# A change to a kernel

A Trainium2 kernel in Tile for eight cores. Each change is traced through the code before it is run; then its result is given, and at the end why.

## The inputs

From the reference program:

~~~python
D_MODEL = 2048
BATCH = 1
SEQ = 512
DEPTH = 1
CHUNK = 64
PLE_DIM = 256
EPS = 1e-6
RET_HEADS = 8
RET_HEAD_DIM = 128
RET_WIDTH = RET_HEADS * RET_HEAD_DIM
ROPE_THETA = 10000.0
SSM_WIDTH = 1024
SSM_GROUP_SIZE = 16
SSM_GROUPS = SSM_WIDTH // SSM_GROUP_SIZE
SSM_STATE = 64
DT_MIN = 1e-3
DT_MAX = 1e-1
IN_COLS = 4 * RET_WIDTH + SSM_WIDTH
N_EXPERT_GROUPS = 4
EXPERTS_PER_GROUP = 8
N_EXPERTS = N_EXPERT_GROUPS * EXPERTS_PER_GROUP
TOP_K_INNER = 2
D_EXPERT = 512
MOE_BLOCK = 128
kernel_name = 'hybrid_retention_s5_hmoe_block'
~~~

## The kernel

This version passes the check below. Parts that the changes do not touch are left out, as marked.

~~~python
import numpy as np
import concourse.bass as bass
from concourse import mybir
F32, F16, BF16 = mybir.dt.float32, mybir.dt.float16, mybir.dt.bfloat16
AF = mybir.ActivationFunctionType
OP = mybir.AluOpType
A8 = ("core_a", "core_b", "hbm")
GROUPS = [list(range(8))]
EPS = 1e-6
def input_shard_spec():
    return {
        "ret_gn_w": (None, A8),
        "ssm_lam_re": (None, A8, None),
        "ssm_lam_im": (None, A8, None),
        "ssm_log_dt": (None, A8),
        "ssm_b_re": (None, A8, None, None),
        "ssm_b_im": (None, A8, None, None),
        "ssm_c_re": (None, A8, None, None),
        "ssm_c_im": (None, A8, None, None),
        "ssm_d": (None, A8),
        "w_glu": (None, None, A8),
        "w_branch_a": (None, None, A8),
        "w_branch_b": (None, None, A8),
        "w_out": (None, None, A8),
        "w_router_group": (None, A8, None),
        "w_router_expert": (None, A8, None),
        "w_ple_gate": (None, None, A8),
        "w_ple": (None, None, A8),
        "norm_f": (A8,),
    }
def _consts():
    f = np.float32
    t = np.arange(512, dtype=f)
    inv = (f(10000.0) ** (-np.arange(64, dtype=f) / f(64))).astype(f)
    ang = (t[:, None] * inv[None, :]).astype(f)
    c, s = np.cos(ang).astype(f).T, np.sin(ang).astype(f).T
    cos = np.concatenate([c, c], 0)
    sin = np.concatenate([s, -s], 0)
    decay = np.tile(np.log1p(-np.exp2(-5.0 - np.arange(8)))[:, None], (1, 128)).astype(f)
    trig = np.concatenate([cos, sin], 1) * f(128 ** -0.25)
    eye = np.eye(128, dtype=f)
    p = np.arange(128)
    iota = np.tile(np.arange(64, dtype=f), (128, 1))
    par = np.stack([((p // 16) % 2 == g).astype(f) for g in range(2)], 1)
    tri = (p[:, None] < p[None, :]).astype(f)
    k4 = np.zeros((4, 132), f)
    for m in range(4):
        for k in range(9):
            k4[m, 4 * k + m] = k
        k4[m, 64 + m] = 1
        k4[m, 96 + m] = 0.5
        k4[m, 100 + m::4] = 1
    k4w = np.zeros((128, 132), f)
    k4w[64:68] = k4
    psel = (p[:, None] // 2 == p[None, :] % 64).astype(f)
    c16 = np.concatenate([eye, tri, np.ones((128, 128), f), iota, par, k4w, psel, (p[:, None] % 64).astype(f)], 1)
    sel = np.zeros((8, 4, 8, 128), f)
    for k in range(8):
        for m in range(4):
            sel[k, m, k, 32 * m:32 * m + 32] = 1
    return trig, decay, c16, sel.reshape(32, 1024)
def kernel(tc, ins, outs, dbg=False):
    nc = tc.nc
    V, S, G, PE, SY = nc.vector, nc.scalar, nc.gpsimd, nc.tensor, nc.sync
    trig_np, decay_np, c16_np, sel_np = _consts()
    dram = lambda a, n: nc.inline_tensor(a, name=n)
    trig_d, decay_d = dram(trig_np, "k_trig"), dram(decay_np, "k_decay")
    sel_d = dram(sel_np.astype(np.float16), "k_sel")
    c16_d = dram(c16_np.astype(np.float16), "k_h")
    F32R, I32 = mybir.dt.float32r, mybir.dt.int32
    AX = mybir.AxisListType.X
    def dump(name, ap, shape, dtype):
        if dbg:
            t = nc.dram_tensor("dbg_" + name, shape, dtype)
            G.dma_start(t[tuple(slice(None) for _ in shape)], ap)
    x_in = ins["x"][0]
    win = ins["w_in"][0]
# ... lines 78 to 80 left out
    pid_v = V.partition_id()
    from contextlib import ExitStack
    es = ExitStack()
    cpool = es.enter_context(tc.sbuf_pool(name="const", bufs=1))
    M = es.enter_context(tc.sbuf_pool(name="map", bufs=1))
    ps = es.enter_context(tc.psum_pool(name="ps", bufs=8))
    def psum(shape, dtype=F32):
        nbank[0] = (nbank[0] + 1) % 8
        return pbank(nbank[0], shape, dtype)
    nbank = [7]
    def at(kb, name, shape, dtype=F32, bufs=1):
        return M.tile(list(shape), dtype, name=name, tag=name, bufs=bufs, offset=int(kb * 1024))
    class Region:
        def __init__(self, spans):
            self.spans = [[int(a * 1024), int(b * 1024)] for a, b in spans]
            self.n = 0
        def tile(self, shape, dtype=F32):
            sz = int(np.prod(shape[1:])) * (2 if dtype in (F16, BF16) else 4)
            sz = (sz + 31) // 32 * 32
            for s in self.spans:
                if s[1] - s[0] >= sz:
                    o = s[0]
                    s[0] += sz
                    self.n += 1
                    return M.tile(list(shape), dtype, name="s%d" % self.n, offset=o)
            raise ValueError("region full")
    ctile = lambda name, shape, dtype=F32: cpool.tile(list(shape), dtype, name=name)
    ET = mybir.EngineType
    ms = tc.manual_schedule(engines={ET.PE, ET.Activation, ET.DVE, ET.Pool, ET.SP})
    ms.__enter__()
    def allgather(dst, src, pattern):
        with tc.collective(replica_groups=GROUPS, shared_outs=[dst], sems=1) as cc:
            inc = cc.remote_dma_broadcast_einops(dst, src, remote_sem=cc.sems[0], repeat=pattern)
            cc.wait_inc(cc.sems[0], inc, acquire=[dst])
    def alltoall(dst, src, pattern):
        with tc.collective(replica_groups=GROUPS, shared_outs=[dst], sems=1) as cc:
            inc = cc.remote_dma_broadcast_einops(dst, src, remote_sem=cc.sems[0], rearrange=pattern)
            cc.wait_inc(cc.sems[0], inc, acquire=[dst])
    def gather_block(dsts, stream=None):
        with tc.collective(replica_groups=GROUPS, shared_outs=dsts, sems=len(dsts), stream=stream) as cc:
            cc.wait_entry_barrier(synchronizes=dsts)
        return cc
    def open_block(dsts, stream):
        cm = tc.collective(replica_groups=GROUPS, shared_outs=dsts, sems=len(dsts), stream=stream)
        return cm, cm.__enter__()
    def pbank(b, shape, dtype=F32):
        return ps.tile(shape, dtype, name="pb%d" % b, tag="pb%d" % b, bufs=1)
    def send(cc, k, dst, src, pattern, a2a=False):
        inc = cc.remote_dma_broadcast_einops(dst, src, remote_sem=cc.sems[k], **({"rearrange": pattern} if a2a else {"repeat": pattern}))
        cc.wait_inc(cc.sems[k], inc, acquire=[dst])
    def t2(name):
        return M.tile([128, 512], F32, name=name, tag="t2", bufs=3, offset=176 * 1024)
    c16 = ctile("c16", [128, 711], F16)
    SY.dma_start(out=c16[:], in_=c16_d[:, :])
    nrow = ctile("nrow", [48, 128], BF16)
    xt = at(0, "xt", [128, 4, 2048], BF16)
    ident16, tri16, ones16 = (c16[:, 128 * i:128 * i + 128] for i in range(3))
    iota, par = c16[:, 384:448], c16[:, 448:450]
    reg = Region([(132.5, 151), (196, 202)])
    st = reg.tile
    R4 = slice(64, 68)
    lam = st([128, 2, 128], BF16)
    ldt = st([128, 2], BF16)
    k4t = st([128, 132])
    selt = at(128, "selt", [32, 1024], F16)
# ... lines 146 to 148 left out
    S.dma_start(out=ldt[R4, :], in_=ins["ssm_log_dt"][0].rearrange("(m g) -> m g", g=2))
    S.dma_start(out=lam[R4, 0, :], in_=ins["ssm_lam_re"][0].rearrange("(m g) p -> m (g p)", g=2))
    SY.dma_start(out=lam[R4, 1, :], in_=ins["ssm_lam_im"][0].rearrange("(m g) p -> m (g p)", g=2))
    S.dma_start(out=nrow[0:16, :], in_=ins["norm_mix"][0].rearrange("(k p) -> k p", p=128))
    xown = at(104, "xown", [128, 1024], BF16)
    SY.dma_start(out=xown[:], in_=x_in[bass.ds(pid * 64, 64), :].rearrange("j (h c) -> (j h) c", h=2))
    for r, s in enumerate(("re", "im")):
        G.dma_start(out=braw[:, r], in_=ins["ssm_b_" + s][0].rearrange("(m g) p c -> (g p) m c", g=2))
    for r, s in enumerate(("re", "im")):
        G.dma_start(out=craw[:, r], in_=ins["ssm_c_" + s][0].rearrange("g c p -> (g c) p"))
    G.dma_start(out=dgn[:, 0:1], in_=ins["ssm_d"][0].rearrange("(p o) -> p o", o=1))
    G.dma_start(out=dgn[:, 1:2], in_=ins["ret_gn_w"][0].rearrange("(p o) -> p o", o=1))
    winr = [at(48 + 8 * j, "winr%d" % j, [128, 16, 128], F32R) for j in range(3)]
    wvg = at(72, "wvg", [128, 16, 256], F32R)
    trig = at(182, "trig", [128, 2, 512])
    lands = {}
    def load_x(q):
        for h in range(2 * q, 2 * q + 2):
            SY.dma_start(out=xt[:, :, 256 * h:256 * h + 256],
                         in_=x_in[:, 256 * h:256 * h + 256].rearrange("(i p) c -> p i c", p=128))
    def load_w(j):
        lands[j] = at({4: 88, 0: 92, 1: 96, 2: 188, 3: 192}[j], "land%d" % j, [128, 16, 128], BF16)
        SY.dma_start(out=lands[j][:], in_=win[:, bass.ds(pid * 128 + 1024 * j, 128)].rearrange("(k p) c -> p k c", p=128))
    wdst = {4: winr[0][:], 0: winr[1][:], 1: winr[2][:], 2: wvg[:, :, 0:128], 3: wvg[:, :, 128:256]}
    def conv(j, eng):
        (eng.copy if eng is S else eng.tensor_copy)(wdst[j], lands[j][:])
    load_x(0)
    load_x(1)
    load_x(2)
    load_x(3)
    SY.dma_start(out=selt[:], in_=sel_d[:, :])
# ... lines 180 to 186 left out
    def load_w2(s, h):
        SY.dma_start(out=w2[:, 8 * h:8 * h + 8, 256 * s:256 * s + 256],
                     in_=wm[1024 * h:1024 * h + 1024, bass.ds(pid * 256 + 2048 * s, 256)].rearrange("(k p) c -> p k c", p=128))
# ... lines 190 to 196 left out
    G.memset(mhalf[:], -0.5)
    def rsqrt(dst, ss, n, name, mul=None):
        v = ctile(name, [128, n])
        G.tensor_scalar(v[:], ss, 1.0 / 2048, EPS, OP.mult, OP.add)
        G.tensor_tensor(dst, v[:], mhalf[:, 0:n], OP.pow)
        if mul is not None:
            G.tensor_scalar(dst, dst, mul, None, OP.mult)
    TWO_PI, INV = 6.2831845, float(np.float32(1.0 / (2 * np.pi)))
    MAGIC = 12582912.0
    def frac_steps(out_ap, in_ap, tmp_ap):
        yield V.tensor_scalar(tmp_ap, in_ap, MAGIC, MAGIC, OP.add, OP.subtract)
        yield V.tensor_tensor(out_ap, in_ap, tmp_ap, OP.subtract)
        yield V.tensor_scalar(out_ap, out_ap, 0.5, -0.5, OP.min, OP.max)
    def cosarg_steps(out_ap, f_ap, tmp_ap):
        yield V.tensor_scalar(tmp_ap, f_ap, 0.25, 1.0, OP.is_gt, OP.mult)
        yield V.scalar_tensor_tensor(out_ap, f_ap, 0.25, tmp_ap, OP.add, OP.subtract)
    def chain(*gens):
        for g in gens:
            yield from g
    def interleave(*gens):
        gens = list(gens)
        while gens:
            for g in list(gens):
                if next(g, "end") == "end":
                    gens.remove(g)
    hT = at(16, "hT", [128, 16, 512], F32R)
    tps = {}
    def transpose_x(q):
        for k2 in (2 * q, 2 * q + 1):
            tps[k2] = tp = psum([128, 2, 512], BF16)
            for kk in range(2):
                kc = 2 * k2 + kk
                for i in range(4):
                    PE.transpose(tp[:, kk, 128 * i:128 * i + 128], xt[:, i, 128 * kc:128 * kc + 128], identb[:])
    def evac_x(q, acts):
        for k2 in (2 * q, 2 * q + 1):
            for kk in range(2):
                kc = 2 * k2 + kk
                if kc - 4 * q in acts:
                    S.activation(hT[:, kc, :], tps[k2][:, kk, :], AF.Copy, scale=nw[:, 0, kc:kc + 1])
                else:
                    V.tensor_scalar(hT[:, kc, :], tps[k2][:, kk, :], nw[:, 0, kc:kc + 1], None, OP.mult)
# ... lines 239 to 277 left out
    AB = s4t[R4, 13:15, :]
# ... lines 279 to 334 left out
    PQ = at(116, "PQ", [32, 4, 128])
# ... lines 336 to 359 left out
    for k4 in range(4):
        S.copy(Wc[:, 2 * k4:2 * k4 + 2].rearrange("p k r c -> p k (r c)"), wps[k4][:])
    def proj(j):
        t = psum([128, 512])
        for k in range(16):
            PE.matmul(t[:], winr[j][:, k, :], hT[:, k, :], start=(k == 0), stop=(k == 15))
        return t
    lst = psum([128, 4, 36])
    for a, src in enumerate((lamk[0:36, 0, :], lamk[0:36, 1, :], mag[0:36, :], tk[0:36, 1, :])):
# ... lines 369 to 380 left out
    tb1 = s5b[:, 2048:3072].rearrange("p (k c) -> p k c", k=8)
    bb = lambda r: bT[:, r, :].unsqueeze(1).to_broadcast([128, 8, 128])
    G.tensor_tensor(tb_[:, 0:8], Wc[:, :, 1, :], bb(1), OP.mult)
    G.tensor_tensor(tb1, Wc[:, :, 1, :], bb(0), OP.mult)
    m64 = lambda i: s5b[:, i:i + 256].rearrange("p (m n) -> p m n", m=4)
    an, ant = m64(3584), m64(3840)
    rc, rsn = m64(3072), m64(3328)
    V.tensor_tensor(ta[:, 0:8], Wc[:, :, 0, :], bb(0), OP.mult)
    V.tensor_tensor(an, iota.unsqueeze(1).to_broadcast([128, 4, 64]),
                    ls[:, 3, 8, :].unsqueeze(2).to_broadcast([128, 4, 64]), OP.mult)
    for _ in chain(frac_steps(an, an, ant), cosarg_steps(rc, an, ant)):
        pass
    conv(0, S)
    SY.dma_start(out=trig[:], in_=trig_d[:, :].rearrange("p (a t) -> p a t", a=2))
    decay = ctile("decay", [128, 1])
    SY.dma_start(out=decay[:], in_=decay_d[bass.ds(pid, 1), :].rearrange("o p -> p o"))
    for s in range(2):
        for h in range(2):
            load_w2(s, h)
    S.activation(rsn, an, AF.Sin, scale=TWO_PI)
    S.activation(rc, rc, AF.Sin, scale=TWO_PI)
    S.activation(ctile("warm", [1, 1])[:], mhalf[0:1, 0:1], AF.Tanh)
    rbp = psum([128, 512])
    for i in range(4):
        PE.matmul(rbp[:, 128 * i:128 * i + 128], rs[:, i:i + 1].to_broadcast([128, 128]), identf, start=True, stop=True)
    rbc = at(167, "rbc", [128, 512])
    S.copy(rbc[:], rbp[:])
    conv(1, S)
    u16 = at(169, "u16", [128, 64, 8], F16)
# ... lines 410 to 414 left out
    wbu = s5b[:, 3584:3840].rearrange("p (r c) -> p r c", r=2)
    v4 = lambda ap: ap.rearrange("p (m c) -> p m c", m=4)
    bxm = lambda r: bx[:, r].rearrange("p m g c -> p m (g c)")
    wsb = lambda r: ws[:, r, :].unsqueeze(2).to_broadcast([128, 4, 32])
    V.tensor_tensor(u16[:].rearrange("p n l -> p (n l)"), pu[:], rbc[:], OP.mult)
    V.tensor_tensor(Bk[:, 1], ta[:, 0:8], tb1, OP.add)
# ... lines 421 to 427 left out
    rho = st([128, 4, 64])
    G.tensor_copy(rho[:], ls[:, 2, 8, :].unsqueeze(2).to_broadcast([128, 4, 64]))
    G.memset(rho[:, :, 0:1], 0.0)
    sv = st([128, 2, 4, 64], F16)
    G.memset(sv[:, :, :, 0:1], 0.0)
    r64 = lambda a: s5b[:, a:a + 512].rearrange("p (r m n) -> p r m n", r=2, m=4)
    inr, z, zs = r64(0), r64(512), r64(1024)
    def rope_parts(pt):
        a, b = t2("ra"), t2("rb")
        V.tensor_tensor(a[:], pt[:], trig[:, 0, :], OP.mult)
        V.tensor_tensor(b[0:64, :], pt[64:128, :], trig[64:128, 1, :], OP.mult)
        V.tensor_tensor(b[64:128, :], pt[0:64, :], trig[0:64, 1, :], OP.mult)
        return a, b
    for m in range(4):
        pin = psum([128, 2, 64])
        for r in range(2):
            for l in range(8):
                PE.matmul(pin[:, r, :], Bk[32 * m:32 * m + 32, r, 7 - l, :], ul[32 * m:32 * m + 32, l, :],
                          start=(l == 0), stop=(l == 7))
        S.copy(inr[:, :, m, :], pin[:])
    conv(2, S)
    conv(3, S)
    pk = proj(2)
    Ck = at(160, "Ck", [128, 2, 9, 128], F16)
    v9 = lambda ap: ap.rearrange("p k (m c) -> p k m c", m=4)
    lk = lambda a: ls[:, a, 0:9, :].unsqueeze(3).to_broadcast([128, 9, 4, 32])
    ct9 = lambda r: v4(cT[:, r]).unsqueeze(1).to_broadcast([128, 9, 4, 32])
    tb1 = at(118, "tb1", [128, 9, 128])
    tc1 = at(122.5, "tc1", [128, 9, 128])
    G.tensor_tensor(v9(tb1[:]), ct9(1), lk(0), OP.mult)
    G.tensor_tensor(v9(tc1[:]), ct9(0), lk(1), OP.mult)
    G.tensor_tensor(v9(ta), ct9(0), lk(0), OP.mult)
    G.tensor_tensor(v9(tb_), ct9(1), lk(1), OP.mult)
    G.tensor_tensor(Ck[:, 1], tb1[:], tc1[:], OP.subtract)
# ... lines 462 to 464 left out
    maskT = at(186, "maskT", [128, 512])
    G.iota(maskT[:], [[1, 512]], base=0, channel_multiplier=-1, allow_small_or_imprecise_dtypes=True)
    za, zb, zc, zd = m64(2048), m64(2304), m64(2560), m64(2816)
    V.tensor_tensor(za, inr[:, 0], rc, OP.mult)
# ... lines 469 to 471 left out
    V.tensor_tensor(zd, inr[:, 0], rsn, OP.mult)
    fl = lambda ap: ap.rearrange("p m n -> p (m n)")
    V.tensor_tensor_scan(fl(zs[:, 0]), fl(rho[:]), fl(z[:, 0]), 0.0, OP.mult, OP.add)
    V.tensor_tensor(z[:, 1], zc, zd, OP.subtract)
    V.tensor_tensor_scan(fl(zs[:, 1]), fl(rho[:]), fl(z[:, 1]), 0.0, OP.mult, OP.add)
    lo = slice(0, 63)
    V.tensor_tensor(za[:, :, lo], zs[:, 0, :, lo], rc[:, :, lo], OP.mult)
    V.tensor_tensor(zb[:, :, lo], zs[:, 1, :, lo], rsn[:, :, lo], OP.mult)
    V.tensor_tensor(zc[:, :, lo], zs[:, 1, :, lo], rc[:, :, lo], OP.mult)
    V.tensor_tensor(sv[:, 0, :, 1:64], za[:, :, lo], zb[:, :, lo], OP.subtract)
    V.tensor_tensor(zd[:, :, lo], zs[:, 0, :, lo], rsn[:, :, lo], OP.mult)
    V.tensor_tensor(sv[:, 1, :, 1:64], zc[:, :, lo], zd[:, :, lo], OP.add)
    V.tensor_tensor(trig[:], trig[:], rbc[:].unsqueeze(1).to_broadcast([128, 2, 512]), OP.mult)
    qa, qb = rope_parts(pq)
    sg = at(170, "sg", [128, 4, 128])
    cvs = {}
    def conv_m(ct, eng):
        cvs[ct] = M.tile([128, 16, 128], F32R, name="cv", tag="cv", bufs=2, offset=48 * 1024)
        (eng.copy if eng is S else eng.tensor_copy)(cvs[ct][:], w2[:, :, 128 * ct:128 * ct + 128])
    slots = [(188, 8)] + [(k, k + 8) for k in (132, 100, 116, 16, 32)] + [(0, 80), (151, 159), (100, 108), (188, 8), (132, 140), (116, 124)]
    ew = [[[], [], []] for _ in range(4)]
    queued = []
    depth = [4]
    def bulk(out_ap, in_ap):
        if len(queued) >= depth[0]:
            SY.keepalive_nop([SY.lower_ap(queued[-depth[0]])])
        SY.dma_start(out=out_ap, in_=in_ap)
        queued.append(out_ap)
    def load_chunk(n, h):
        e, a = n // 3, n % 3
        src = ins[("w_exp_gate", "w_exp_up", "w_exp_down")[a]][0, bass.ds(pid * 4 + e, 1)].rearrange("o r f -> (o r) f")
        off = slots[n][h // 4] + 2 * (h % 4)
        t_ = at(off, "ew%d_%d" % (n, h), [128, 1, 1024] if a == 2 else [128, 2, 512], BF16)
        if a == 2:
            f, c = h // 2, h % 2
            bulk(t_[:], src[128 * f:128 * f + 128, 1024 * c:1024 * c + 1024].rearrange("(k p) f -> p k f", p=128))
        else:
            bulk(t_[:], src[256 * h:256 * h + 256, :].rearrange("(k p) f -> p k f", p=128))
        ew[e][a].append(t_)
    def load_upto(m):
        for c in range(len(queued), m):
            load_chunk(order[c // 8], c % 8)
    def hold(ap):
        SY.keepalive_nop([SY.lower_ap(ap)])
# ... lines 516 to 520 left out
    SY.dma_start(out=nrow[16:32, :], in_=ins["norm_ffn"][0].rearrange("(k p) -> k p", p=128))
    SY.dma_start(out=nrow[32:48, :], in_=ins["norm_ple"][0].rearrange("(k p) -> k p", p=128))
    SY.dma_start(out=wglu[:], in_=ins["w_glu"][0].rearrange("(k p) c -> p k c", p=128))
    SY.dma_start(out=wba[:], in_=ins["w_branch_a"][0].rearrange("(k p) c -> p k c", p=128))
    SY.dma_start(out=wbb[:], in_=ins["w_branch_b"][0].rearrange("(k p) c -> p k c", p=128))
    SY.dma_start(out=wple[:], in_=ins["w_ple"][0].rearrange("(k p) c -> p k c", p=128))
    load_upto(4)
    nwo = ctile("nwo", [128, 2, 2])
    def vg_mm(i):
        pvg = psum([128, 2, 128])
        for k in range(16):
            PE.matmul(pvg[:].rearrange("p a c -> p (a c)"), hT[:, k, 128 * i:128 * i + 128], wvg[:, k, :], start=(k == 0), stop=(k == 15))
        return pvg
    def vg_out(i, pvg):
        S.activation(v32[:, i, :], pvg[:, 0, :], AF.Copy, scale=rs[:, i:i + 1])
        th = M.tile([128, 128], F32, name="th", tag="th", bufs=2, offset=172 * 1024)
        S.activation(th[:], pvg[:, 1, :], AF.Tanh, scale=rsh[:, i:i + 1])
        V.scalar_tensor_tensor(sg[:, i, :], th[:], 1.0, pvg[:, 1, :], OP.add, OP.mult)
# ... lines 539 to 560 left out
    py = psum([128, 8, 64])
# ... lines 562 to 592 left out
    SY.dma_start(out=wout[:], in_=ins["w_out"][0].rearrange("(k p) c -> p k c", p=128))
    load_upto(8)
    gt = at(64, "gt", [128, 4, 512])
    def gate_mm(ct):
        t = psum([128, 512])
        for k in range(16):
            PE.matmul(t[:], cvs[ct][:, k, :], hT[:, k, :], start=(k == 0), stop=(k == 15))
        return t
    def gate_out(ct, t):
        V.tensor_tensor(gt[:, ct, :], t[:], rbc[:], OP.mult)
        S.activation(gt[:, ct, :], gt[:, ct, :], AF.Tanh, scale=0.5)
# ... lines 604 to 625 left out
    v2k = ctile("v2k", [128, 4])
    V.tensor_scalar(v2k[:].unsqueeze(2), mv[:, :, 1:2], 2048.0, None, OP.mult)
    rsqrt(rg[:], v2k[:], 4, "nt2")
    gate_out(1, g1)
# ... lines 630 to 651 left out
    wr16 = at(148, "wr16", [128, 2, 36], BF16)
    wr = at(148.25, "wr", [128, 2, 36])
    rowv = at(199, "rowv", [1, 292], BF16)
    brt = at(149, "brt", [128, 292])
    nfb = brt[:, 36:292]
    SY.dma_start(out=wr16[:, :, 0:4], in_=ins["w_router_group"][0].rearrange("(k p) c -> p k c", p=128))
    SY.dma_start(out=wr16[:, :, 4:36], in_=ins["w_router_expert"][0].rearrange("(k p) c -> p k c", p=128))
    SY.dma_start(out=rowv[:, 0:4], in_=ins["b_router_group"][:, :])
    SY.dma_start(out=rowv[:, 4:36], in_=ins["b_router_expert"][:, :])
    SY.dma_start(out=rowv[:, 36:292], in_=ins["norm_f"].rearrange("(o d) -> o d", o=1))
    pin_ = at(200, "pin", [128, 4, 256], BF16)
    SY.dma_start(out=pin_[:], in_=ins["p"][0, 0].rearrange("(i p) c -> p i c", p=128))
    load_upto(21)
    hold(yrs[:])
    load_upto(28)
    nwp2 = psum([128, 48], BF16)
    PE.transpose(nwp2[:], nrow[:], identb[0:48, 0:48])
    pbr = psum([128, 292])
    PE.matmul(pbr[:], ones16[0:1, :], rowv[:], start=True, stop=True)
    V.tensor_copy(nw[:, 1:3, :].rearrange("p a k -> p (a k)"), nwp2[:, 16:48])
    S.copy(brt[:], pbr[:])
    V.tensor_copy(nwo[:], nw[:, 1:3, bass.ds(pid_v * 2, 2)])
    V.tensor_scalar(nwo[:, 1, :], nwo[:, 1, :], 2.0 ** -8, None, OP.mult)
    V.tensor_tensor(wr[:], wr16[:], nwo[:, 0, :].unsqueeze(2).to_broadcast([128, 2, 36]), OP.mult)
    mgs = at(169, "mgs", [128, 2, 512], F16)
    mga = at(48, "mga", [128, 2, 8, 512], F16)
    def ple_in():
# ... lines 679 to 685 left out
        for i in range(4):
# ... lines 687 to 689 left out
            S.activation(pw[:, i, :], t[:], AF.Copy, scale=0.5)
        return pw
    cc2 = gather_block([mga[:, 0], mga[:, 1]])
    for ct in range(2):
        pb = psum([128, 512])
        for r in range(8):
            PE.matmul(pb[:], wbb[:, r, 128 * ct:128 * ct + 128], ag2a[:, r, :], start=(r == 0), stop=(r == 7))
        m2 = gt[:, 2 + ct, :]
        V.scalar_tensor_tensor(m2, m2, 1.0, pb[:], OP.add, OP.mult)
        pa = psum([128, 512])
        for r in range(8):
            PE.matmul(pa[:], wba[:, r, 128 * ct:128 * ct + 128], yra[:, r, :], start=(r == 0), stop=(r == 7))
        m1 = t2("m1")
        V.scalar_tensor_tensor(m1[:], gt[:, ct, :], 1.0, pa[:], OP.add, OP.mult)
        V.scalar_tensor_tensor(mgs[:, ct, :], m2, 0.25, m1[:], OP.mult, OP.add)
        send(cc2, ct, mga[:, ct], mgs[:, ct, :], "R p t -> S p R t")
        hold(mgs[:, ct, :])
        load_upto((30, 42)[ct])
    depth[0] = 5
    selw = at(184, "selw", [128, 2048], F16)
    selv = selw[:].rearrange("p (e s) -> p e s", e=32)
    io = at(178, "io", [128, 2, 64])
    G.tensor_scalar(io[:, 0], iota, 2.0, -64.0, OP.mult, OP.add)
    G.tensor_tensor(io[:, 1], io[:, 0], io[:, 0], OP.mult)
    G.tensor_scalar(io[:, 1], io[:, 1], -0.25, None, OP.mult)
    G.memset(selw[96:128], 0.0)
    G.tensor_copy(selv[96:97], io[96:97, 1].unsqueeze(1).to_broadcast([1, 32, 64]))
    idq = lambda r: ident16[r, r].unsqueeze(2).to_broadcast([32, 32, 64])
    qr_ = [slice(32 * n, 32 * n + 32) for n in range(4)]
    S.mul(selv[qr_[0]], idq(qr_[0]), -1.0)
    V.tensor_tensor(selv[qr_[1]], idq(qr_[1]), io[qr_[1], 0].unsqueeze(1).to_broadcast([32, 32, 64]), OP.mult)
    S.copy(selv[qr_[2]], idq(qr_[2]))
    x2t = [at(k, "x2t%d" % k, [128, 2, 256]) for k in (96, 182)]
    x2 = lambda i: x2t[i // 2][:, i % 2, :]
    x2s = at(180, "x2s", [128, 4, 256], F16)
    x2T = at(167, "x2T", [128, 2, 4, 128])
    plog = at(150.25, "plog", [128, 4, 37])
    x2h = [at(k, "x2h%d" % k, [128, 2, 8, 256], F16) for k in (64, 88)]
    x2a = lambda i, r, c: x2h[i // 2][:, i % 2, r, c:c + 128]
    junk = at(175.625, "junk", [128, 256], BF16)
    plogA = at(171, "plogA", [128, 8, 148])
    cmp_, ccp = open_block([plogA[:], x2h[0][:], x2h[1][:]], "p")
    pxs = [psum([128, 256]) for _ in range(4)]
    pl = psum([128, 4, 36])
    def out_mm(ct, i):
        for r in range(8):
            PE.matmul(pxs[i][:], mga[:, ct, r, 128 * i:128 * i + 128], wout[:, 2 * r + ct, :],
                      start=(ct == 0 and r == 0), stop=(ct == 1 and r == 7))
    def x2_tr(i):
        tp = psum([128, 2, 128])
        for k in range(2):
            PE.transpose(tp[:, k, :], x2(i)[:, 128 * k:128 * k + 128], identf)
        S.copy(x2T[:, :, i, :], tp[:])
        S.activation(junk[:], x2(i), AF.Square, accum_out=plog[:, i, 36:37])
    def x2_log(i):
        for k in range(2):
            PE.matmul(pl[:, i, :], x2T[:, k, i, :], wr[:, k, :], start=(k == 0), stop=(k == 1))
    for i in range(4):
        out_mm(0, i)
    for i in range(4):
        out_mm(1, i)
        V.scalar_tensor_tensor(x2(i), pxs[i][:], 0.5, xo[:, i, :], OP.mult, OP.add)
        V.tensor_scalar(x2s[:, i, :], x2(i), 0.0625, None, OP.mult)
        if i >= 1:
            x2_tr(i - 1)
# ... lines 755 to 762 left out
    for _ in range(6):
        PE.matmul(warm[:], identf, identf, start=True, stop=True)
    send(ccp, 0, plogA[:], plog[:].rearrange("p i c -> p (i c)"), "R p f -> S p R f")
    for h in range(2):
# ... lines 767 to 775 left out
    lgs = rt.tile([128, 4, 36])
# ... lines 777 to 779 left out
    lg = rt.tile([128, 4, 36])
# ... lines 781 to 789 left out
    el = rt.tile([128, 4, 32])
# ... lines 791 to 795 left out
    mka = rt.tile([128, 4, 2, 32])
# ... lines 797 to 800 left out
    for i in range(4):
        for j in range(i + 1):
            PE.matmul(pp[:, i, :], tri16 if j == i else ones16, mk[:, j, :], start=(j == 0), stop=(j == i))
    pc = psum([128, 32])
    for j in range(4):
# ... lines 806 to 808 left out
    posa = rt.tile([128, 4, 32])
    V.scalar_tensor_tensor(posa[:], pp[:], 1.0, mk[:], OP.add, OP.mult)
    pos = ctile("pos", [128, 4, 4], F16)
    V.tensor_scalar(pos[:], posa[:, :, bass.ds(pid_v * 4, 4)], 1.0, None, OP.subtract)
    oh = at(167, "oh", [128, 16, 64], F16)
    for i in range(4):
        oi = oh[:, 4 * i:4 * i + 4, :]
        V.tensor_tensor(oi, iota.unsqueeze(1).to_broadcast([128, 4, 64]), pos[:, i, :].unsqueeze(2).to_broadcast([128, 4, 64]), OP.is_equal)
        V.tensor_scalar(oi, oi, r2x[:, i:i + 1], None, OP.mult)
    left = ctile("left", [1, 33], I32)
    V.tensor_reduce(left[:, 32:33], pc[0:1, :], axis=AX, op=OP.max)
    V.tensor_scalar(left[:, 32:33], left[:, 32:33], 64, None, OP.subtract)
    V.tensor_scalar(left[:, 0:32], pc[0:1, :], 64.0, None, OP.subtract)
    hg = at(48, "hg", [128, 16, 256], F16)
    ph = [psum([128, 2, 256]) for _ in range(8)]
    def disp(i, ks):
        for kc in ks:
            PE.matmul(ph[kc // 2][:, kc % 2, :], x2a(i, kc // 2, 128 * (kc % 2)),
                      oh[:, 4 * i:4 * i + 4, :].rearrange("p e s -> p (e s)"), start=(i == 0 and kc % 2 == 0), stop=(i == 3), skip_group_check=True)
    disp(0, range(16))
    disp(1, range(16))
    for ks in (range(0, 8), range(8, 12), range(12, 16)):
        disp(2, ks)
        disp(3, ks)
        for kc in ks:
            if (kc // 2) % 2:
                S.activation(hg[:, kc, :], ph[kc // 2][:, kc % 2, :], AF.Copy, scale=nw[:, 1, kc:kc + 1])
            else:
                V.tensor_scalar(hg[:, kc, :], ph[kc // 2][:, kc % 2, :], nw[:, 1, kc:kc + 1], None, OP.mult)
    dl, tl, wa = ctile("dl", [128, 4]), ctile("tl", [128, 4]), ctile("wa", [128, 4, 2])
    def weights(dst, tmp):
        V.tensor_reduce(gs[:], ge[:], axis=AX, op=OP.add)
        V.reciprocal(gw[:], gs[:])
        V.tensor_tensor(dl[:].unsqueeze(2), m8[:, :, 0:1], m8[:, :, 1:2], OP.subtract)
        S.activation(tl[:], dl[:], AF.Tanh, scale=0.5)
        V.tensor_scalar(wa[:, :, 0:1], tl[:].unsqueeze(2), 0.5, 0.5, OP.mult, OP.add)
        V.tensor_scalar(wa[:, :, 1:2], tl[:].unsqueeze(2), -0.5, 0.5, OP.mult, OP.add)
        V.tensor_tensor(wa[:], wa[:], bc(gw[:], 2), OP.mult)
        V.tensor_tensor(tmp, mka[:], wa[:].unsqueeze(3).to_broadcast([128, 4, 2, 32]), OP.mult)
        V.tensor_tensor(dst, tmp[:, :, 0, :], tmp[:, :, 1, :], OP.add)
    def overflow(e, wgt):
        po, wt = at(172, "po", [128, 4]), at(172.125, "wt", [128, 4])
        V.tensor_scalar(po[:].unsqueeze(2), posa[:, :, bass.ds(e, 1)], 1.0, None, OP.subtract)
        V.tensor_copy(wt[:].unsqueeze(2), wgt[:, :, bass.ds(e, 1)])
        so = at(174, "so", [128, 4, 64], F16)
        oo = at(174.5, "oo", [128, 4, 64], F16)
        for i in range(4):
            V.tensor_scalar(so[:, i, :], iota, po[:, i:i + 1], wt[:, i:i + 1], OP.is_equal, OP.mult)
            V.tensor_scalar(oo[:, i, :], iota, po[:, i:i + 1], r2x[:, i:i + 1], OP.is_equal, OP.mult)
        ho = at(98, "ho", [128, 16, 64], F16)
        for k2 in range(2):
            t = psum([128, 8, 64])
            for kk in range(8):
                kc = 8 * k2 + kk
                for i in range(4):
                    PE.matmul(t[:, kk, :], x2a(i, kc // 2, 128 * (kc % 2)), oo[:, i, :],
                              start=(i == 0), stop=(i == 3))
            V.tensor_tensor(ho[:, 8 * k2:8 * k2 + 8, :], t[:], nw[:, 1, 8 * k2:8 * k2 + 8].unsqueeze(2).to_broadcast([128, 8, 64]), OP.mult)
        acts = []
        for n in ("w_exp_gate", "w_exp_up"):
            wsrc = ins[n][0, bass.ds(e, 1)].rearrange("o (k p) f -> p (o k) f", p=128)
            ts = []
            for h in range(2):
                wt_ = M.tile([128, 8, 512], BF16, name="wo_", tag="wo_", bufs=1, offset=56 * 1024)
                SY.dma_start(out=wt_[:], in_=wsrc[:, 8 * h:8 * h + 8, :])
                t = psum([128, 4, 64])
                for f in range(4):
                    for k in range(8):
                        PE.matmul(t[:, f, :], wt_[:, k, 128 * f:128 * f + 128], ho[:, 8 * h + k, :], start=(k == 0), stop=(k == 7))
                ts.append(t)
            g = M.tile([128, 4, 64], F32, name="go_", tag="go_", bufs=2, offset=178 * 1024 + 2048)
            V.tensor_copy(g[:], ts[0][:])
            V.tensor_tensor(g[:], g[:], ts[1][:], OP.add)
            acts.append(g)
        th = at(171, "tho", [128, 4, 64])
        S.activation(th[:], acts[0][:], AF.Tanh, scale=0.5)
        V.scalar_tensor_tensor(th[:], th[:], 1.0, acts[0][:], OP.add, OP.mult)
        ao = at(175, "ao", [128, 4, 64], BF16)
        V.scalar_tensor_tensor(ao[:], th[:], 0.5, acts[1][:], OP.mult, OP.mult)
        wd = M.tile([128, 4, 256], BF16, name="wd_", tag="wd_", bufs=1, offset=56 * 1024)
        SY.dma_start(out=wd[:], in_=ins["w_exp_down"][0, bass.ds(e, 1)][:, :, bass.ds(pid * 256, 256)].rearrange("o (k p) d -> p (o k) d", p=128))
        t = psum([64, 256])
        for f in range(4):
            PE.matmul(t[:], ao[:, f, :], wd[:, f, :], start=(f == 0), stop=(f == 3))
        yo_ = at(175.5, "yo_", [64, 256], BF16)
        V.tensor_copy(yo_[:], t[:])
        ts_ = psum([64, 4, 128], F16)
        for i in range(4):
            PE.transpose(ts_[:, i, :], so[:, i, :], ident16)
        st_ = at(173, "st_", [64, 4, 128], F16)
        V.tensor_copy(st_[:], ts_[:])
        for i in range(4):
            t = psum([128, 256])
            PE.matmul(t[:], st_[:, i, :], yo_[:], start=True, stop=True)
            V.tensor_tensor(x2(i), x2(i), t[:], OP.add)
    over = nc.values_load(left[0:1, 32:33], min_val=-64, max_val=448)
    with tc.If(over > 0):
        wgt, wtmp = at(176.5, "wgt", [128, 4, 32], F16), at(169, "wtmp", [128, 4, 2, 32])
        weights(wgt[:], wtmp[:])
        warm_up = psum([128, 128])
        for _ in range(56):
            PE.matmul(warm_up[:], ident16, ident16, start=True, stop=True)
        keep = at(176, "keep", [128, 4, 32])
        V.tensor_copy(keep[:], posa[:])
        with tc.For_i(0, 7):
            more = nc.values_load(left[0:1, 32:33], min_val=-512, max_val=448)
            with tc.If(more > 0):
                V.tensor_scalar(posa[:], posa[:], 64.0, None, OP.subtract)
                with tc.For_i(0, 32) as e:
                    n_e = nc.values_load(left[0:1, bass.ds(e, 1)], min_val=-512, max_val=448)
                    with tc.If(n_e > 0):
                        overflow(e, wgt)
                V.tensor_scalar(left[:], left[:], 64, None, OP.subtract)
        V.tensor_copy(posa[:], keep[:])
    pw16 = at(169, "pw16", [128, 4, 4, 32], F16)
    weights(pw16[:, :, 2], mka[:])
    V.memset(pw16[:, :, 3], 0.0)
    V.memset(pw16[:, :, 3, 0:1], 1.0)
    V.tensor_scalar(posa[:], posa[:], 65.0, -33.0, OP.min, OP.add)
    V.tensor_tensor(pw16[:, :, 0], posa[:], posa[:], OP.mult)
    V.tensor_copy(pw16[:, :, 1], posa[:])
    ev = [0]
    def evac(dst, src):
        ev[0] += 1
        if ev[0] % 2:
            V.tensor_copy(dst, src)
        else:
            S.copy(dst, src)
    swT = at(56, "swT", [128, 16, 512], F16)
    pwT = at(170, "pwT", [128, 4, 128], F16)
    def sw_tr():
        t = psum([128, 4, 128], F16)
        for i in range(4):
            PE.transpose(t[:, i, :], pw16[:, i].rearrange("p a e -> p (a e)"), ident16)
        V.tensor_copy(pwT[:], t[:])
    def sw_build():
        for c in range(16):
            b = psum([128, 512])
            PE.matmul(b[:], selw[:, 128 * c:128 * c + 128], pwT[:].rearrange("p i t -> p (i t)"), start=True, stop=True)
            if c % 2:
                S.activation(swT[:, c, :], b[:], AF.Relu)
            else:
                V.tensor_scalar(swT[:, c, :], b[:], 0.0, None, OP.max)
    Y = at(88, "Y", [128, 2, 2048], BF16)
    recv = at(32.5, "recv", [128, 2, 8, 256], BF16)
    def gate_mm2(e):
        t = psum([128, 2, 4, 64])
        for a in range(2):
            for k in range(16):
                for f in range(4):
                    PE.matmul(t[:, a, f, :], ew[e][a][k // 2][:, k % 2, 128 * f:128 * f + 128], hg[:, k, 64 * e:64 * e + 64],
                              start=(a == 0 and k == 0 and f == 0), stop=(k == 15), skip_group_check=True)
        return t
    def gate_act(t):
        gx = M.tile([128, 4, 64], F32, name="gx", tag="gx", bufs=2, offset=173 * 1024)
        S.activation(gx[:], t[:, 0], AF.Tanh, scale=0.5)
        V.scalar_tensor_tensor(gx[:], gx[:], 1.0, t[:, 0], OP.add, OP.mult)
        a2 = M.tile([128, 4, 64], BF16, name="a2", tag="a2", bufs=4, offset=175 * 1024)
        V.scalar_tensor_tensor(a2[:], gx[:], 0.5, t[:, 1], OP.mult, OP.mult)
        return a2
    def down(q, a2s):
        yb = [psum([128, 512]) for c in range(4)]
        for f in range(4):
            for c in range(4):
                for b in range(2):
                    PE.matmul(yb[c][64 * b:64 * b + 64, :], a2s[b][:, f, :], ew[2 * q + b][2][2 * f + c // 2][:, 0, 512 * (c % 2):512 * (c % 2) + 512],
                              start=(f == 0), stop=(f == 3), skip_group_check=True)
        for c in range(4):
            evac(Y[:, q, 512 * c:512 * c + 512], yb[c][:])
    px3 = {}
    def x3_mm(i, q, rs_=range(8)):
        if q == 0:
            px3[i] = psum([128, 256])
        for r in rs_:
            PE.matmul(px3[i][:], swT[:, 2 * r + q, 128 * i:128 * i + 128], recv[:, q, r, :],
                      start=(q == 0 and r == 0), stop=(q == 1 and r == 7))
    t0 = gate_mm2(0)
    a0 = gate_act(t0)
    load_upto(80)
    sw_tr()
    t1 = gate_mm2(1)
    a1 = gate_act(t1)
    sw_build()
    cma, cca = open_block([recv[:, q] for q in range(2)], "a")
    down(0, (a0, a1))
    load_upto(96)
    wpg = at(72, "wpg", [128, 16, 256], BF16)
    send(cca, 0, recv[:, 0], Y[:, 0].rearrange("p (s d) -> p s d", s=8), "R p S d -> S p R d", a2a=True)
    cma.__exit__(None, None, None)
    t2_ = gate_mm2(2)
    a2_ = gate_act(t2_)
    t3 = gate_mm2(3)
    x3_mm(0, 0)
    x3_mm(1, 0)
    a3 = gate_act(t3)
    down(1, (a2_, a3))
    send(cca, 1, recv[:, 1], Y[:, 1].rearrange("p (s d) -> p s d", s=8), "R p S d -> S p R d", a2a=True)
    hold(Y[:, 1])
    for k in range(4):
        SY.dma_start(out=wpg[:, 4 * k:4 * k + 4, :], in_=ins["w_ple_gate"][0, 512 * k:512 * k + 512, :].rearrange("(k p) c -> p k c", p=128))
    for i in range(2, 4):
        x3_mm(i, 0)
    x3 = at(104, "x3", [128, 4, 256])
    x3s = at(178, "x3s", [128, 4, 129])
    x3h = lambda i, a, b: x3s[:, i, 0:128].bitcast(F16)[:, a:b]
    x3a = at(0, "x3a", [128, 4, 8, 129])
    fin = at(150.875, "fin", [128, 4, 8, 129])
# ... lines 1016 to 1018 left out
    def x3_sum(i, rs_=range(8)):
        x3_mm(i, 1, rs_)
        V.tensor_tensor(x3[:, i, :], px3[i][:], x2(i), OP.add)
        jk = M.tile([128, 256], F32, name="jk", tag="jk", bufs=2, offset=100 * 1024)
        S.activation(jk[:], x3[:, i, :], AF.Square, scale=2.0 ** -12.5, accum_out=x3s[:, i, 128:129])
    def x3_tr(i):
        tp = psum([128, 2, 128])
        for k in range(2):
            PE.transpose(tp[:, k, :], x3[:, i, 128 * k:128 * k + 128], identf)
        V.tensor_tensor(x3h(i, 0, 256).rearrange("p (k t) -> p k t", k=2), tp[:], nwo[:, 1, :].unsqueeze(2).to_broadcast([128, 2, 128]), OP.mult)
    ss3, rs3 = ctile("ss3", [128, 4]), ctile("rs3", [128, 4])
    ss4, rs4 = ctile("ss4", [128, 4]), ctile("rs4", [128, 4])
    ob = at(116, "ob", [128, 4, 2048], BF16)
    def ple_mm(i):
        t = psum([128, 256])
        for k in range(16):
            PE.matmul(t[:], x3a[:, i, k // 2, 64 * (k % 2):64 * (k % 2) + 64].bitcast(F16), wpg[:, k, :], start=(k == 0), stop=(k == 15))
        return t
    def inv_rms(dst, ss, name, c):
        v = ctile(name, [128, 1])
        G.tensor_scalar(v[:], ss, c * 2048 * EPS, None, OP.add)
        G.tensor_tensor(dst, v[:], mhalf[:, 0:1], OP.pow)
    def ple_scale(i):
        V.tensor_reduce(ss3[:, i:i + 1], x3a[:, i, :, 128:129].rearrange("p r o -> p (r o)"), axis=AX, op=OP.add)
        inv_rms(rs3[:, i:i + 1], ss3[:, i:i + 1], "nt4%d" % i, 2.0 ** -25)
    def ple_out(i, t):
        tg_ = M.tile([128, 256], F32, name="tg_", tag="tg_", bufs=2, offset=108 * 1024)
        S.activation(tg_[:], t[:], AF.Tanh, scale=rs3[:, i:i + 1])
        V.scalar_tensor_tensor(tg_[:], tg_[:], 1.0, pw[:, i, :], OP.add, OP.mult)
        V.tensor_tensor(tg_[:], tg_[:], x3[:, i, :], OP.add)
        jk2 = M.tile([128, 256], F32, name="jk2", tag="jk2", bufs=2, offset=110 * 1024)
        S.activation(jk2[:], tg_[:], AF.Square, scale=2.0 ** -5.5, accum_out=ogs[:, i, 128:129])
        V.tensor_tensor(ogs[:, i, 0:128].bitcast(BF16), tg_[:], nfb, OP.mult)
        send(ccc, i, fin[:, i], ogs[:, i, :], "R p f -> S p R f")
    def final_sum(i):
        V.tensor_reduce(ss4[:, i:i + 1], fin[:, i, :, 128:129].rearrange("p r o -> p (r o)"), axis=AX, op=OP.add)
        inv_rms(rs4[:, i:i + 1], ss4[:, i:i + 1], "nt5%d" % i, 2.0 ** -11)
    def final_out(i):
        V.tensor_scalar(ob[:, i, :].rearrange("p (r d) -> p r d", r=8), fin[:, i, :, 0:128].bitcast(BF16), rs4[:, i:i + 1], None, OP.mult)
        SY.dma_start(out=out[128 * i:128 * i + 128, :], in_=ob[:, i, :])
    def x3_send(i):
        send(ccb, i, x3a[:, i], x3s[:, i, :], "R p f -> S p R f")
# ... lines 1061 to 1086 left out
    final_out(0)
    final_sum(1)
    ple_out(3, p3)
    final_out(1)
    final_sum(2)
    final_out(2)
    final_sum(3)
    final_out(3)
    dump("x3", x3[:], [128, 4, 256], F32)
    ms.__exit__(None, None, None)
    es.close()
    return None
~~~

## The check

Each version is built for the chip and then run in the instruction-level simulator with its race detector on. The run must end, and the outputs must be finite and agree with the reference within bounds. A version can fail by a data race, a semaphore race, a deadlock, NaN or inf, wrong values, a read of memory that it has not written, or a refusal by the build. The simulator fills memory that was never written with NaN and refuses most reads of bytes that still belong to an earlier tile. Tile gives a tile its slot at its first write; tiles of one tag take their slots in the order in which the code first writes them, while other ready work may be reordered; a deadlock over slots is found when the kernel is built.

## Change 1, to the kernel above

~~~diff
--- before.py
+++ after.py
@@ -34,10 +34,8 @@
     inv = (f(10000.0) ** (-np.arange(64, dtype=f) / f(64))).astype(f)
     ang = (t[:, None] * inv[None, :]).astype(f)
     c, s = np.cos(ang).astype(f).T, np.sin(ang).astype(f).T
-    cos = np.concatenate([c, c], 0)
-    sin = np.concatenate([s, -s], 0)
     decay = np.tile(np.log1p(-np.exp2(-5.0 - np.arange(8)))[:, None], (1, 128)).astype(f)
-    trig = np.concatenate([cos, sin], 1) * f(128 ** -0.25)
+    trig = np.concatenate([c, s], 1) * f(128 ** -0.25)
     eye = np.eye(128, dtype=f)
     p = np.arange(128)
     iota = np.tile(np.arange(64, dtype=f), (128, 1))
@@ -53,7 +51,14 @@
     k4w = np.zeros((128, 132), f)
     k4w[64:68] = k4
     psel = (p[:, None] // 2 == p[None, :] % 64).astype(f)
-    c16 = np.concatenate([eye, tri, np.ones((128, 128), f), iota, par, k4w, psel, (p[:, None] % 64).astype(f)], 1)
+    rows = np.zeros((128, 11), f)
+    for a in range(4):
+        r = (p // 8) % 4 == a
+        for e in range(8):
+            rows[r & (p % 8 == (0 if a == 3 else e)), e] = 1
+    for col, (a, v) in zip((8, 8, 9, 10), ((0, -1), (2, 1), (1, 1), (3, 1))):
+        rows[(p // 8) % 4 == a, col] = v
+    c16 = np.concatenate([eye, tri, np.ones((128, 128), f), iota, par, k4w, psel, (p[:, None] % 64).astype(f), rows], 1)
     sel = np.zeros((8, 4, 8, 128), f)
     for k in range(8):
         for m in range(4):
@@ -130,7 +135,7 @@
         cc.wait_inc(cc.sems[k], inc, acquire=[dst])
     def t2(name):
         return M.tile([128, 512], F32, name=name, tag="t2", bufs=3, offset=176 * 1024)
-    c16 = ctile("c16", [128, 711], F16)
+    c16 = ctile("c16", [128, 722], F16)
     SY.dma_start(out=c16[:], in_=c16_d[:, :])
     nrow = ctile("nrow", [48, 128], BF16)
     xt = at(0, "xt", [128, 4, 2048], BF16)
@@ -391,7 +396,7 @@
     for _ in chain(frac_steps(an, an, ant), cosarg_steps(rc, an, ant)):
         pass
     conv(0, S)
-    SY.dma_start(out=trig[:], in_=trig_d[:, :].rearrange("p (a t) -> p a t", a=2))
+    SY.dma_start(out=trig[0:64], in_=trig_d[:, :].rearrange("p (a t) -> p a t", a=2))
     decay = ctile("decay", [128, 1])
     SY.dma_start(out=decay[:], in_=decay_d[bass.ds(pid, 1), :].rearrange("o p -> p o"))
     for s in range(2):
@@ -446,6 +451,8 @@
                           start=(l == 0), stop=(l == 7))
         S.copy(inr[:, :, m, :], pin[:])
     conv(2, S)
+    S.copy(trig[64:128, 0, :], trig[0:64, 0, :])
+    S.mul(trig[64:128, 1, :], trig[0:64, 1, :], -1.0)
     conv(3, S)
     pk = proj(2)
     Ck = at(160, "Ck", [128, 2, 9, 128], F16)
@@ -488,7 +495,7 @@
     def conv_m(ct, eng):
         cvs[ct] = M.tile([128, 16, 128], F32R, name="cv", tag="cv", bufs=2, offset=48 * 1024)
         (eng.copy if eng is S else eng.tensor_copy)(cvs[ct][:], w2[:, :, 128 * ct:128 * ct + 128])
-    slots = [(188, 8)] + [(k, k + 8) for k in (132, 100, 116, 16, 32)] + [(0, 80), (151, 159), (100, 108), (188, 8), (132, 140), (116, 124)]
+    slots = [(188, 8)] + [(132, 140), (72, 108), (116, 124), (16, 24), (32, 40)] + [(0, 80), (151, 159), (100, 108), (188, 8), (132, 140), (116, 124)]
     ew = [[[], [], []] for _ in range(4)]
     queued = []
     depth = [4]
@@ -661,9 +668,9 @@
     SY.dma_start(out=rowv[:, 36:292], in_=ins["norm_f"].rearrange("(o d) -> o d", o=1))
     pin_ = at(200, "pin", [128, 4, 256], BF16)
     SY.dma_start(out=pin_[:], in_=ins["p"][0, 0].rearrange("(i p) c -> p i c", p=128))
-    load_upto(21)
+    load_upto(23)
     hold(yrs[:])
-    load_upto(28)
+    load_upto(30)
     nwp2 = psum([128, 48], BF16)
     PE.transpose(nwp2[:], nrow[:], identb[0:48, 0:48])
     pbr = psum([128, 292])
@@ -704,21 +711,18 @@
         V.scalar_tensor_tensor(mgs[:, ct, :], m2, 0.25, m1[:], OP.mult, OP.add)
         send(cc2, ct, mga[:, ct], mgs[:, ct, :], "R p t -> S p R t")
         hold(mgs[:, ct, :])
-        load_upto((30, 42)[ct])
+        load_upto((32, 44)[ct])
     depth[0] = 5
-    selw = at(184, "selw", [128, 2048], F16)
-    selv = selw[:].rearrange("p (e s) -> p e s", e=32)
-    io = at(178, "io", [128, 2, 64])
+    selw = at(184, "selw", [128, 8, 64], F16)
+    abc = at(185, "abc", [128, 3])
+    io = at(178, "io", [128, 3, 64])
+    G.tensor_copy(abc[:], c16[:, 719:722])
     G.tensor_scalar(io[:, 0], iota, 2.0, -64.0, OP.mult, OP.add)
     G.tensor_tensor(io[:, 1], io[:, 0], io[:, 0], OP.mult)
-    G.tensor_scalar(io[:, 1], io[:, 1], -0.25, None, OP.mult)
-    G.memset(selw[96:128], 0.0)
-    G.tensor_copy(selv[96:97], io[96:97, 1].unsqueeze(1).to_broadcast([1, 32, 64]))
-    idq = lambda r: ident16[r, r].unsqueeze(2).to_broadcast([32, 32, 64])
-    qr_ = [slice(32 * n, 32 * n + 32) for n in range(4)]
-    S.mul(selv[qr_[0]], idq(qr_[0]), -1.0)
-    V.tensor_tensor(selv[qr_[1]], idq(qr_[1]), io[qr_[1], 0].unsqueeze(1).to_broadcast([32, 32, 64]), OP.mult)
-    S.copy(selv[qr_[2]], idq(qr_[2]))
+    G.tensor_scalar(io[:, 1], io[:, 1], -0.25, abc[:, 2:3], OP.mult, OP.mult)
+    G.tensor_scalar(io[:, 2], io[:, 0], abc[:, 1:2], abc[:, 0:1], OP.mult, OP.add)
+    G.tensor_tensor(io[:, 2], io[:, 2], io[:, 1], OP.add)
+    G.tensor_tensor(selw[:], c16[:, 711:719].unsqueeze(2).to_broadcast([128, 8, 64]), io[:, 2].unsqueeze(1).to_broadcast([128, 8, 64]), OP.mult)
     x2t = [at(k, "x2t%d" % k, [128, 2, 256]) for k in (96, 182)]
     x2 = lambda i: x2t[i // 2][:, i % 2, :]
     x2s = at(180, "x2s", [128, 4, 256], F16)
@@ -845,7 +849,8 @@
         V.tensor_scalar(wa[:, :, 1:2], tl[:].unsqueeze(2), -0.5, 0.5, OP.mult, OP.add)
         V.tensor_tensor(wa[:], wa[:], bc(gw[:], 2), OP.mult)
         V.tensor_tensor(tmp, mka[:], wa[:].unsqueeze(3).to_broadcast([128, 4, 2, 32]), OP.mult)
-        V.tensor_tensor(dst, tmp[:, :, 0, :], tmp[:, :, 1, :], OP.add)
+        half = [tmp[:, :, n, :] if len(dst.shape) == 3 else tmp[:, :, n, :].rearrange("p i (g e) -> p i g e", g=4) for n in range(2)]
+        V.tensor_tensor(dst, half[0], half[1], OP.add)
     def overflow(e, wgt):
         po, wt = at(172, "po", [128, 4]), at(172.125, "wt", [128, 4])
         V.tensor_scalar(po[:].unsqueeze(2), posa[:, :, bass.ds(e, 1)], 1.0, None, OP.subtract)
@@ -920,13 +925,14 @@
                         overflow(e, wgt)
                 V.tensor_scalar(left[:], left[:], 64, None, OP.subtract)
         V.tensor_copy(posa[:], keep[:])
-    pw16 = at(169, "pw16", [128, 4, 4, 32], F16)
-    weights(pw16[:, :, 2], mka[:])
-    V.memset(pw16[:, :, 3], 0.0)
-    V.memset(pw16[:, :, 3, 0:1], 1.0)
+    pw16 = at(169, "pw16", [128, 4, 4, 4, 8], F16)
+    pg = posa[:].rearrange("p i (g e) -> p i g e", g=4)
+    weights(pw16[:, :, :, 2], mka[:])
+    V.memset(pw16[:, :, :, 3], 0.0)
+    V.memset(pw16[:, :, :, 3, 0:1], 1.0)
     V.tensor_scalar(posa[:], posa[:], 65.0, -33.0, OP.min, OP.add)
-    V.tensor_tensor(pw16[:, :, 0], posa[:], posa[:], OP.mult)
-    V.tensor_copy(pw16[:, :, 1], posa[:])
+    V.tensor_tensor(pw16[:, :, :, 0], pg, pg, OP.mult)
+    V.tensor_copy(pw16[:, :, :, 1], pg)
     ev = [0]
     def evac(dst, src):
         ev[0] += 1
@@ -939,16 +945,18 @@
     def sw_tr():
         t = psum([128, 4, 128], F16)
         for i in range(4):
-            PE.transpose(t[:, i, :], pw16[:, i].rearrange("p a e -> p (a e)"), ident16)
+            PE.transpose(t[:, i, :], pw16[:, i].rearrange("p g a e -> p (g a e)"), ident16)
         V.tensor_copy(pwT[:], t[:])
-    def sw_build():
-        for c in range(16):
-            b = psum([128, 512])
-            PE.matmul(b[:], selw[:, 128 * c:128 * c + 128], pwT[:].rearrange("p i t -> p (i t)"), start=True, stop=True)
-            if c % 2:
-                S.activation(swT[:, c, :], b[:], AF.Relu)
+    def sw_build(cc):
+        bs = [psum([128, 512]) for g in range(4)]
+        for g in range(4):
+            PE.matmul(bs[g][:], selw[32 * g:32 * g + 32, 2 * cc:2 * cc + 2, :].rearrange("p e s -> p (e s)"),
+                      pwT[32 * g:32 * g + 32].rearrange("p i t -> p (i t)"), start=True, stop=True)
+        for g in range(4):
+            if g % 2:
+                S.activation(swT[:, 4 * g + cc, :], bs[g][:], AF.Relu)
             else:
-                V.tensor_scalar(swT[:, c, :], b[:], 0.0, None, OP.max)
+                V.tensor_scalar(swT[:, 4 * g + cc, :], bs[g][:], 0.0, None, OP.max)
     Y = at(88, "Y", [128, 2, 2048], BF16)
     recv = at(32.5, "recv", [128, 2, 8, 256], BF16)
     def gate_mm2(e):
@@ -988,19 +996,22 @@
     sw_tr()
     t1 = gate_mm2(1)
     a1 = gate_act(t1)
-    sw_build()
+    sw_build(0)
     cma, cca = open_block([recv[:, q] for q in range(2)], "a")
     down(0, (a0, a1))
     load_upto(96)
     wpg = at(72, "wpg", [128, 16, 256], BF16)
     send(cca, 0, recv[:, 0], Y[:, 0].rearrange("p (s d) -> p s d", s=8), "R p S d -> S p R d", a2a=True)
     cma.__exit__(None, None, None)
+    sw_build(2)
     t2_ = gate_mm2(2)
     a2_ = gate_act(t2_)
+    sw_build(1)
     t3 = gate_mm2(3)
+    a3 = gate_act(t3)
+    sw_build(3)
     x3_mm(0, 0)
     x3_mm(1, 0)
-    a3 = gate_act(t3)
     down(1, (a2_, a3))
     send(cca, 1, recv[:, 1], Y[:, 1].rearrange("p (s d) -> p s d", s=8), "R p S d -> S p R d", a2a=True)
     hold(Y[:, 1])
~~~

### Trace

1. The hunks, in order.
- `_consts`: `trig` shrinks from [128, 1024] to [64, 1024], holding c and s only.
- `rows` [128, 11] is appended to `c16`; tile `c16` goes from 711 to 722 columns.
- The trig DMA fills `trig[0:64]`; ACT fills `trig[64:128]` after `conv(2, S)`.
- `slots[2]` goes from (100, 108) to (72, 108).
- `load_upto` limits go 21→23, 28→30, 30→32 and 42→44.
- `selw` becomes [128, 8, 64] at 184; `abc` is new at 185; `io` gains a third plane; Pool alone builds them.
- `weights` accepts a four-dimensional `dst`; `pw16` is laid out as (i, g, a, e).
- `sw_build(cc)` uses four K=32 matmuls into four banks; it is called in the order 0, 2, 1, 3; `gate_act(t3)` moves ahead of `x3_mm`.

2. Trig. The old rows 64..127 were c for cosine and -s for sine, with the same scale factor. `S.copy(trig[64:128, 0, :], trig[0:64, 0, :])` gives c and `S.mul(trig[64:128, 1, :], trig[0:64, 1, :], -1.0)` gives -s. The source is 64 partitions from 0 and the destination 64 partitions from 64, both in SBUF and fp32, which ACT may read and write. Is anything read before it is written? The first printed reader of the upper half is `V.tensor_tensor(trig[:], trig[:], rbc[:]...`, after both ACT lines; `rope_parts(pq)` is later still. The DMA precedes the ACT lines in program order, so the dependency is tracked. Does ACT stall in a cycle? The trig DMA is issued on SP before the `load_w2` calls and waits on nothing that these ACT lines produce.

3. Constant columns. 3·128 + 64 + 2 + 132 + 128 + 1 = 711, so `rows` covers 711..721. `c16[:, 711:719]` is the expert selector and `c16[:, 719:722]` the three coefficients. Bytes go from 1422 to 1444 a partition, one 32-byte step of growth at most; the const pool total cannot be formed here.

4. The values of `selw`. Let p = 32g + 8a + e and u = s-32. `io[:, 0]` = 2u. `io[:, 1]` = (2u)²·(-0.25)·abc2, which is -u² only at a = 3. `io[:, 2]` = 2u·abc1 + abc0, then plus `io[:, 1]`. By block: a=0 gives -1, a=1 gives 2u, a=2 gives 1, a=3 gives -u². The selector is 1 at column e for p%8 = e when a < 3; for a = 3, rows with p%8 = 0 carry 1 in all eight columns and the other rows carry 0. All magnitudes are at most 1024, whole numbers that fp16 holds exactly.

5. Operand legality on Pool. `G.tensor_scalar(io[:, 1], io[:, 1], -0.25, abc[:, 2:3], ...)` mixes an immediate with a pointer scalar. The next line has two pointers, both fp32, so they share a dtype; `abc` exists as an fp32 copy of the fp16 columns. Everything is in SBUF. The Trainium skill's page on DVE scalar operands describes an immediate as fp32 whatever the other scalar's dtype, which presupposes such a mix on that engine; for Pool it does not say, and no printed line forbids it. The Pool lines are lane-local and Tile supplies the waits.

6. Space for these. `selw` takes 1024 bytes, 184..185 KiB; `abc` starts at 185; `io` takes 768 bytes, 178..178.75, below `x2s` at 180; `x2t1` ends at 184. `selw` and `pwT` (170..171) now live until `sw_build(3)`. Does anything claim them between? The printed writers there are `gx` at 173..175, `a2` at 175..177, `Y`, `recv` at 32.5..40.5, the weight chunks and `swT` at 56..72. None overlaps.

7. `pw16`. Plane a=0 receives d² (d = posa-33 clipped), a=1 d, a=2 the weight, a=3 zeros with 1 at e=0 in each g. `weights(pw16[:, :, :, 2], mka[:])` has shape [128, 4, 4, 8]; `half` splits 32 into (4, 8), so shapes agree. In `overflow`'s setup `wgt[:]` is three-dimensional and keeps the old form. Three free dimensions already occur in `v9`. `pg` is a view taken before `posa` is clipped, but it is read after the clip, so it sees the clipped values. The transpose flattens "g a e" contiguously, so partition 32g + 8a + e of `pwT` meets the same row of `selw`.

8. The product. Column (e, s) in group g sums -d² + 2ud + w - u² = w - (d-u)². ReLU leaves w at d = u. An overflowed token has d = 32 against u ≤ 31, giving w - 1 or less; an unselected one has d = -33. Output chunk `4 * g + cc` must hold experts 8g + 2cc and the next: global pair index (8g + 2cc)/2 = 4g + cc. First trip g=0, cc=0: chunk 0; middle g=2, cc=1: chunk 9; last g=3, cc=3: chunk 15.

9. Were all chunks written before `x3_mm`? q=0 reads 2r, that is 0, 2, …, 14, whose cc is 0 or 2. `sw_build(0)` and `sw_build(2)` precede `x3_mm(0, 0)`. q=1 needs cc 1 and 3, also built by then.

10. Row tiles. Different row tiles may not write one PSUM bank together, as the Trainium skill's PSUM page warns. Here `bs[g]` are four separate tags, so each row tile has its own bank. Stationary and moving operands both start at 32g, at most 96, as the `Bk[32 * m...]` matmuls do. Each output is 512 fp32 columns, one bank.

11. Bank rotation from `t0` as count 1: `sw_tr` 2, `t1` 3, `sw_build(0)` 4-7, `down(0)` 8-11, `sw_build(2)` 12-15, `t2_` 16, `sw_build(1)` 17-20, `t3` 21, `sw_build(3)` 22-25, `px3[0]` 26, `px3[1]` 27, `down(1)` 28-31, `px3[2]` 32, `px3[3]` 33. Each count n needs n-8 finished: 11 follows `gate_act(t1)`; 24 replaces 16 after `gate_act(t2_)`; 29 replaces 21, and `gate_act(t3)` now stands earlier; 30-33 replace banks drained inside `sw_build(3)`. The old order also reached 26 at `px3[0]`, so the unprinted tail gets the same banks.

12. Slot 72..80. `wvg` lived at 72..88 and ends with the `vg_mm` work. `gt` and `x2h[0]` end at 72, `swT` ends at 72, slot 6's second half starts at 80. `wpg` at 72 is loaded after `hold(Y[:, 1])`, long after `down(0)` has read expert 0's down weights. `slots[8]` keeps (100, 108), so only its second half still shares with `slots[2]`; the tile release orders that. The offsets of `w2`, `wout`, `yra` and `ag2a`, and the list `order`, are left out.

13. Do the raised limits make a cycle on SP? Chunks 21 and 22 now go ahead of `hold(yrs[:])`, 28 and 29 ahead of the first `send(cc2, ...)`, 30 and 31 ahead of the second. The throttle in `bulk` waits only on earlier queued chunks. Overlap with a live tile would delay SP until its readers end; the printed lines show no such reader depending on a later SP instruction. With the offsets unseen this cannot be settled further.

14. Forecast. No fault was found. The riskiest new access is the chunk load into 72..80 beside unprinted tiles; `wpg = at(72, ...)` being written only after `hold(Y[:, 1])` closes the later side, and the earlier side rests on `wvg` being finished. The second risk is the four row-tile matmuls, closed by `bs = [psum([128, 512]) for g in range(4)]`. A pass is expected.

Verdict before the run: it passes the check (chance of passing: 84 in 100).

### Result

The version passed the check.

## Why change 1 passed

A near version deadlocked:

~~~text
concourse.bass_interp.DeadlockException: Deadlock detected!
Tile pb7_2743 (needed by I-2749, InstMatmult from kernel.py::982) is waiting for a slot of tag 'pb7' (without tag= or offset=, a tile's tag is its name) of pool 'ps' (bufs=1); all of that tag's slots are held by pb7_2706.
If the tiles on a line above must be live at the same time, raise bufs= for their tag or give some of them another tag.
Core 0, ins I-2750, InstMatmult from kernel.py::982 deadlocked waiting for instruction I-2749, InstMatmult from kernel.py::982 to start in instruction I-2750
[cut]
~~~

From that version to this one:

~~~diff
--- before.py
+++ after.py
@@ -669,7 +669,7 @@
     pin_ = at(200, "pin", [128, 4, 256], BF16)
     SY.dma_start(out=pin_[:], in_=ins["p"][0, 0].rearrange("(i p) c -> p i c", p=128))
-    load_upto(22)
+    load_upto(23)
     hold(yrs[:])
-    load_upto(29)
+    load_upto(30)
     nwp2 = psum([128, 48], BF16)
     PE.transpose(nwp2[:], nrow[:], identb[0:48, 0:48])
@@ -712,5 +712,5 @@
         send(cc2, ct, mga[:, ct], mgs[:, ct, :], "R p t -> S p R t")
         hold(mgs[:, ct, :])
-        load_upto((31, 43)[ct])
+        load_upto((32, 44)[ct])
     depth[0] = 5
     selw = at(184, "selw", [128, 8, 64], F16)
@@ -1009,8 +1009,8 @@
     sw_build(1)
     t3 = gate_mm2(3)
+    a3 = gate_act(t3)
+    sw_build(3)
     x3_mm(0, 0)
-    a3 = gate_act(t3)
     x3_mm(1, 0)
-    sw_build(3)
     down(1, (a2_, a3))
     send(cca, 1, recv[:, 1], Y[:, 1].rearrange("p (s d) -> p s d", s=8), "R p S d -> S p R d", a2a=True)
@@ -1108,12 +1108,2 @@
     es.close()
     return None
-def dbg_check(T, ref, relerr):
-    import jax
-    return
-    yg = np.concatenate([T(c, 'dbg_yg') for c in range(8)], 0).T
-    yr = np.concatenate([T(c, 'dbg_yr') for c in range(8)], 0).T
-    y = ref['ys5'][0]
-    print('yg', relerr(yg, 2 * np.asarray(jax.nn.gelu(y))), 'yret', relerr(yr, ref['yret'][0]))
-    for n in ('x2', 'x3'):
-        a = np.concatenate([T(c, 'dbg_' + n).transpose(1, 0, 2).reshape(512, 256) for c in range(8)], 1)
-        print(n, relerr(a, ref[n][0]))
~~~

The easiest place to break is the bank rotation around `down(1, (a2_, a3))`. `psum` steps through eight tags, each with `bufs=1`, so the n-th tile needs the (n-8)-th released. With `t0` as 1, `t3` is 21, `sw_build(3)` takes 22 to 25, `px3[0]` and `px3[1]` are 26 and 27, and `yb` in `down(1, ...)` takes 28 to 31. Tiles 30 and 31 reuse 22 and 23, which `sw_build(3)` has already drained into `swT`.

The near version wrote `x3_mm(0, 0)` and `x3_mm(1, 0)` before `sw_build(3)`, so `px3[0]` and `px3[1]` were 22 and 23, and `yb[2]` and `yb[3]` asked for their banks. `px3[i]` is freed only after `x3_sum`, which reads `recv[:, 1]`; that is filled by `send(cca, 1, ...)` from `Y[:, 1]`, which `down(1, ...)` produces. The cycle cannot open. The message reports a matmul at `kernel.py::982` waiting for tag `pb7`, held by `pb7_2706`; counted from the hunk headers, that line is the matmul into `yb[c]` in `down`. `yb[0]` and `yb[1]` follow tiles 20 and 21, which drain without `down(1, ...)`, so the first to stick is `yb[2]`, behind `px3[0]`. The `load_upto` limits that also differ take no PSUM tile.

The rule comes from the code's `bufs=1` and the message: a tag's slot must be free before the next tile's first write. That build gives no program, so nothing reaches a chip.

The trace in hindsight. The forecast was right. Step 11 decided it: counts 22 to 25 for `sw_build(3)`, 26 and 27 for the first `px3` tiles, and 30 to 33 on "banks drained inside `sw_build(3)`" all recount. It did not spell out that `px3[0]` and `px3[1]` stay held until `x3_sum`, which is what makes the order binding, and step 14 ranked the chunk load and the row tiles as riskier. 

Steps 12 and 13 rested on the left-out offsets and `order`; step 5 rested on an open point about mixed scalars on Pool. The pass settles those for the build and the simulator only; a chip was not run.

To carry over. When calls that take tiles from a rotating set of eight one-buffer PSUM tags are reordered, number every allocation and check that the tile eight places earlier is released without needing the new one, above all for accumulators such as `px3` that stay open across a later exchange.
